# A change to a kernel

A Trainium2 kernel in raw Bass. Each change is traced through the code before it is run; then its result is given, and at the end why.

## The inputs

From the reference program:

~~~python
D_MODEL = 1024
BATCH = 1
SEQ = 256
DEPTH = 1
DEC_BATCH = 8
DEC_SEQ = 4
PAST_LEN = 256
PAGE_SIZE = 128
N_HEADS = 8
HEAD_DIM = D_MODEL // N_HEADS
N_KV_HEADS = 2
GROUP = N_HEADS // N_KV_HEADS
N_IDX_HEADS = 8
IDX_DIM = 64
TOPK_MAX = 256
Q_BLOCK = 128
D_CONV = D_MODEL
CONV_WIDTH = 31
N_SUBKEYS = 128
N_EXPERTS = N_SUBKEYS * N_SUBKEYS
PEER_HEADS = 8
PEER_KEY_DIM = 256
PEER_HALF = PEER_KEY_DIM // 2
PEER_TOPK = 16
PEER_CHUNK = 256
N_ADA = 6
EPS = 1e-6
NEG_INF = -1e30
SPLITS = (N_HEADS * HEAD_DIM, N_KV_HEADS * HEAD_DIM, N_KV_HEADS * HEAD_DIM,
          N_IDX_HEADS * IDX_DIM, IDX_DIM, N_IDX_HEADS, 2 * D_CONV, 2 * D_MODEL)
D_IN = sum(SPLITS)
F32 = jnp.float32
kernel_name = 'dsa_conformer_peer_adaln_decode_step'
~~~

The reference program's inputs, by name, type and shape:

~~~text
x_prompt: float32 [1, 256, 1024]
x_sample: float32 [8, 4, 1024]
cache_k: float32 [20, 128, 2, 128]
cache_v: float32 [20, 128, 2, 128]
cache_idx_k: float32 [20, 128, 64]
state_conv: float32 [8, 30, 1024]
page_table: int32 [8, 2]
c_prompt: float32 [1, 1024]
c_sample: float32 [8, 1024]
w_ada: float32 [1024, 6144]
b_ada: float32 [6144]
g_norm1: float32 [1024]
g_norm2: float32 [1024]
w_in: float32 [1024, 6216]
g_q: float32 [128]
g_k: float32 [128]
w_o_attn: float32 [1024, 1024]
w_dw: float32 [31, 1024]
b_dw: float32 [1024]
ln_g: float32 [1024]
ln_b: float32 [1024]
w_conv_out: float32 [1024, 1024]
w_out: float32 [1024, 1024]
w_q_peer: float32 [1024, 2048]
sub_keys1: float32 [128, 128]
sub_keys2: float32 [128, 128]
u_emb: float32 [16384, 1024]
v_emb: float32 [16384, 1024]
~~~

## The kernel

This version passes the check below. Parts that the changes do not touch are left out, as marked.

~~~python
from contextlib import ExitStack
import numpy as np
import concourse.bass as bass
from concourse import mybir
P = 128
D = 1024
KC = D // P
TP, NSEQ, TD = 256, 8, 4
TS = NSEQ * TD
T = TP + TS
NQ = TP // P
NT = NQ + 1
NG = 1 + NSEQ
H, KV = 8, 2
HG = H // KV
IH, ID = 8, 64
CW = 31
LEFT = CW - 1
PAGE, NPAGES = 128, 2
PAST = PAGE * NPAGES
PROMPT_TOPK = TP // 4
SAMPLE_TOPK = (PAST + TD) // 4
NSUB, PH, PTOP = 128, 8, 16
# ... lines 24 to 26 left out
R = 4
ADA_COLS = 512
NGRP = 6 * D // ADA_COLS
NFIRST = 2 * D // ADA_COLS
# ... lines 31 to 42 left out
TILE, NLIN = {}, NFIRST * R
# ... lines 44 to 48 left out
CW_ADA = 32
# ... lines 50 to 74 left out
POS = {("ada", g, s): i * R + s for i, g in enumerate(FIRST) for s in range(R)}
LOADS = [g * R + s for g in FIRST for s in range(R)]
for key in PLAN:
    if key[0] not in ("v", "turn"):
        POS[key] = len(LOADS)
        LOADS.append(at_of(key))
# ... lines 81 to 92 stand in the diff
    return 16 * ((pos - NWIDE) // R + 1)
def slot_of(c):
    return (NRING + c) % R
def loads_before(c):
    return (NRING + c - NWIDE) // R
BANKED = [key for key in PLAN if key[0] not in ("conv_a", "ada")]
NBANK = 2
# ... lines 100 to 108 left out
STAGES = [("conv_a", "conv_g", "ki", "qi", "k", "q", "gate_a", "gate_b"), ("conv_out",), ("attn_out",), ("out",), ("peer_q",)]
CUT = [key for key in PLAN if any(key[0] in kinds for kinds in STAGES) and key not in (("conv_a", 0), ("conv_g", 0))]
# ... lines 111 to 113 left out
QK = [("k", n) for n in range(KV)] + [("q", n) for n in range(H)]
# ... lines 115 to 123 left out
def build(nc, a):
    f32, f32r, bf16 = mybir.dt.float32, mybir.dt.float32r, mybir.dt.bfloat16
    i32, u32 = mybir.dt.int32, mybir.dt.uint32
    ALU, ACT, AX = mybir.AluOpType, mybir.ActivationFunctionType, mybir.AxisListType
    with ExitStack() as ctx:
        def sb(name, *shape, dt=f32):
            return ctx.enter_context(nc.sbuf_tensor(name, [P] + list(shape), dt))
        def sem(name):
            return ctx.enter_context(nc.semaphore(name))
# ... lines 133 to 138 left out
        NBIG = NSUB * T
        big = sb("big", NBIG)
        with ExitStack() as before_gates:
# ... lines 142 to 145 left out
            scl = sb_early("scl", 2, KC, NG)
            ident = sb_early("ident", P)
            ones = sb_early("ones", P)
# ... lines 149 to 155 stand in the diff
            def take(self, *shape, dt=None):
                n = int(np.prod(shape))
                v = self.tensor[:, self.at:self.at + n]
                self.at += n
                assert self.at <= self.size, (self.at, self.size)
                if dt is not None:
                    v = v.bitcast(dt)
                names = "abcd"[:len(shape)]
                if len(shape) > 1:
                    v = v.rearrange(f"p ({' '.join(names)}) -> p {' '.join(names)}",
                                    **{c: s for c, s in zip(names[1:], shape[1:])})
                return v
# ... lines 168 to 208 left out
        rz.at = z_at
# ... lines 210 to 220 left out
        s_q = rz.take(KV, NSEQ, H * TD)
# ... lines 222 to 225 left out
        r1.at = m_at
# ... lines 227 to 245 left out
        ri.at = i_at
# ... lines 247 to 249 left out
        late = Region(big, NBIG)
# ... lines 251 to 257 left out
        va = late.take(NT, 2 * PH, PTOP)
        ix = late.take(NT, 2 * PH, PTOP, dt=u32)
        cand = sc.rearrange("p t (h c) k -> p t h (c k)", c=2)
        tv = late.take(NT, PH, PTOP)
        tj = late.take(NT, PH, PTOP, dt=u32)
        tab_u = late.take(2, NT, PH * PTOP, dt=u32)
        tsel = late.take(NT, 3, PH * PTOP)
# ... lines 265 to 303 stand in the diff
        iota_ps = ps[7][:, 0:P]
        conv_ps = pa[3][:, :].rearrange("p (k t) -> p k t", t=TP)
# ... lines 306 to 311 left out
        wide_loaded = [sem(f"wide_loaded{n}") for n in range(NWIDE)]
# ... lines 313 to 319 left out
        u_done = sem("u_done")
        bank_done = sem("bank_done")
        o_done = sem("o_done")
        hi_ready = sem("hi_ready")
        lo_ready = sem("lo_ready")
        hi_used = sem("hi_used")
        act_stored = [sem(f"act_stored{s}") for s in range(2)]
        act_loaded = [sem(f"act_loaded{s}") for s in range(2)]
# ... lines 328 to 334 stand in the diff
        y_scaled = sem("y_scaled")
        y_odd = sem("y_odd")
        s_unfolded = sem("s_unfolded")
# ... lines 338 to 350 left out
        w_hi = sem("w_hi")
        w_lo = sem("w_lo")
# ... lines 353 to 367 left out
        zeroed = sem("zeroed")
# ... lines 369 to 410 left out
        normed = sem("normed")
        turned = sem("turned")
        turned_copied = sem("turned_copied")
# ... lines 414 to 420 stand in the diff
        s_exped = sem("s_exped")
        s_normed = sem("s_normed")
        s_back = sem("s_back")
# ... lines 424 to 436 left out
        top_exp = sem("top_exp")
        picks = sem("picks")
        picks_turned = sem("picks_turned")
# ... lines 440 to 446 stand in the diff
        y_out = sem("y_out")
        stored = sem("stored")
        dve_step = sem("dve_step")
# ... lines 450 to 453 left out
        def _(sp):
            def load(n, slot):
                sp.dma_start(ring[:, slot, :], a["stream"][n]).then_inc(tile_loaded[slot], 16)
            def load_page(n):
                page = sp.value_load(pages[0:1, n:n + 1], min_val=0, max_val=a["cache_k"].shape[0] - 1)
                for dst, src in ((cache_i[0:ID, n], "cache_i"), (cache_i[ID:P, n], "cache_i"),
                                 (cache_k[:, n].rearrange("p v n -> p (v n)"), "cache_k"), (cache_v[:, n], "cache_v")):
                    sp.dma_start(dst, a[src][bass.ds(page, 1)].rearrange("o p n -> (o p) n")).then_inc(cache_in, 16)
            for n, at in enumerate(LOADS):
                if n < NWIDE:
                    sp.dma_start(wide_tiles[:, n], a["stream"][at]).then_inc(wide_loaded[n], 16)
                    continue
                if n >= NWIDE + R:
                    sp.wait_ge(tile_done, n - R + 1)
# ... lines 468 to 471 left out
                late = n - POS["attn_out", 2]
                if 0 <= late < 2 * R:
                    sp.wait_ge(s_mixed, 1)
                    sp.dma_start(late_tiles[:, late], a["stream"][LATE[late]]).then_inc(late_loaded[late], 16)
                if n == POS["conv_out", 0]:
                    sp.wait_ge(qk_ready, len(QK))
                    sp.wait_ge(act_evac, ACT_EVAC["v", NT - 1])
                    sp.dma_start(a["kT"], kT).then_inc(stored, 16)
                    sp.dma_start(a["v_prompt"], vtok[:, 0:NQ, 0:KV * P]).then_inc(stored, 16)
                    sp.dma_start(a["v_sample"], vtok[0:TS, NQ, 0:KV * P]).then_inc(stored, 16)
                    sp.dma_start(a["kiT"], ki[0:ID]).then_inc(stored, 16)
            for c in range(R):
                sp.wait_ge(tile_done, NRING + c - R + 1)
                load(NLIN + c, slot_of(c))
            def load_expert(c, n):
                sp.wait_ge(hi_ready, c + 1)
                sp.wait_ge(lo_ready, c + 1)
                sp.dma_start(ring[:, slot_of(n), :],
                             a["stream"][bass.ds(c + (NLIN + R), 1)].rearrange("o p n -> (o p) n"))\
                    .then_inc(tile_loaded[slot_of(n)], 16)
            def u_turn(g):
# ... lines 493 to 527 stand in the diff
                if k == KC - 2:
                    sp.wait_ge(s_scaled, 2)
                    sp.dma_start(a["yT"][:, :, TP:T], ye[:, :, TP:T]).then_inc(stored, 16)
                sp.dma_start(a["yT"][:, k:k + 2, 0:TP], ye[:, k:k + 2, 0:TP]).then_inc(stored, 16)
            sp.wait_ge(stored, 16 * 9)
        @block.gpsimd
        def _(pool):
            pool.dma_start(pages[0:1, :], a["pages"]).then_inc(pages_in, 16)
            nc.gpsimd.memset(cs, 0.0).then_inc(zeroed, 1)
            nc.gpsimd.memset(ones[:, :], 1.0).then_inc(zeroed, 1)
            nc.gpsimd.memset(eps, EPS).then_inc(zeroed, 1)
            nc.gpsimd.memset(zp[:, :, 0:LEFT], 0.0).then_inc(zeroed, 1)
            nc.gpsimd.memset(pick_head, 0.0).then_inc(zeroed, 1)
            pool.wait_ge(zeroed, 5)
            nc.gpsimd.memset(pick_head[:, len(QK) - 1:len(QK)], 1.0).then_inc(zeroed, 1)
            def low_tile(n):
# ... lines 544 to 546 left out
                nc.gpsimd.tensor_tensor(split[:, n % 2, 1], ring[:, POS[CUT[n]] % R, :], split[:, n % 2, 0].bitcast(f32),
                                        ALU.subtract).then_inc(lin_lo, 1)
# ... lines 549 to 558 left out
            for n in range(NHEAD - 2):
                low_tile(n)
                if n in (6, 9):
                    part = slice((n - 6) // 3 * KC // 2, ((n - 6) // 3 + 1) * KC // 2)
                    pool.dma_start(v_w[:, part], a["v_w"][:, part]).then_inc(vw_in, 16)
                if n == 12:
                    for dst, src in ((dist_w, "dist"), (causal_w, "causal")):
                        pool.dma_start(dst, a[src]).then_inc(mask_in, 16)
# ... lines 567 to 573 left out
            add_chunk(KC - 1)
            low_tiles(("gate_a",))
# ... lines 576 to 582 stand in the diff
            for k in range(KC):
                pool.wait_ge(rhs_hi, KC + k + 1)
                nc.gpsimd.tensor_tensor(rhs_other[:, 1, k * T:(k + 1) * T], y[:, k],
                                        rhs_other[:, 0, k * T:(k + 1) * T].bitcast(f32), ALU.subtract).then_inc(rhs_lo, 1)
            pool.wait_ge(lin_lo, CUT.index(("attn_out", 0)))
            for kind in ("attn_out", "out"):
                low_tiles((kind,))
# ... lines 590 to 595 left out
            def cut_low(c, n, used, value=None):
# ... lines 597 to 599 left out
                nc.gpsimd.tensor_tensor(split[:, (n + ODD) % 2, 1], ring[:, slot_of(n), :], split[:, (n + ODD) % 2, 0].bitcast(f32),
                                        ALU.subtract).then_inc(lo_ready, 1)
            for n in range(R):
                cut_low(n, n, *((u_done, n - 1) if n >= 2 else (tile_done, NRING)) if n else (tile_done, NRING - 1))
            with pool.Fori(1, NSUB // R) as g:
                for n in range(R):
# ... lines 606 to 638 stand in the diff
                    nc.gpsimd.tensor_tensor(picked, picked, gate2[:, :, 1:NG].unsqueeze(3).to_broadcast([P, KC, NSEQ, TD]),
                                            ALU.mult).then_inc(s_scaled, 1)
                    pool.wait_ge(s_scaled, 1)
                    nc.gpsimd.tensor_tensor(ye[:, :, TP:T], dtmp.rearrange("p (k c) -> p k c", c=TS), xe[:, :, TP:T],
                                            ALU.add).then_inc(s_scaled, 1)
        @block.scalar
        def _(eng):
# ... lines 646 to 648 left out
            def root(value):
                eng.wait_ge(stats, value)
                nc.scalar.activation(rstd, stb[:, 0:T], ACT.Sqrt, bias=eps, scale=1.0 / D).then_inc(stat_r, 1)
            eng.dma_start(cT, a["cT"]).then_inc(c_in, 16)
            eng.dma_start(x[:, :, :], a["xT"]).then_inc(inputs, 16)
            for dst, src in ((ident[:, :], "ident"), (iota_f, "iota"), (gnorm[:, :, :], "gnorm"), (badaT, "badaT")):
                eng.dma_start(dst, a[src]).then_inc(consts, 16)
            eng.wait_ge(c_in, 16)
            eng.wait_ge(zeroed, 1)
            nc.scalar.activation(cs[:, :, 0:NG], cT, ACT.Sigmoid).then_inc(c_sig, 1)
            square_all(x, inputs, 16)
            eng.wait_ge(zeroed, 6)
# ... lines 661 to 680 left out
            def cut_tile(key):
                n, at = CUT.index(key), POS[key]
# ... lines 683 to 693 left out
            for key in HEAD:
                kind, m = key[:2]
                if kind not in ("v", "turn", "ada"):
                    at = POS[key] + 1
# ... lines 698 to 708 left out
                elif kind == "conv_g":
                    eng.wait_ge(tile_done, POS[key] + 1)
                    nc.scalar.activation(sig[:, m], lin[BANK[key]][:, 0:T], ACT.Sigmoid).then_inc(sig_ready, 1)
                    if m in (1, 2):
                        part = slice((m - 1) * KC // 2, m * KC // 2)
# ... lines 714 to 723 left out
                elif kind == "v":
                    eng.wait_ge(v_done, m + 1)
                    rows = tokens(m)[1]
# ... lines 727 to 768 left out
            for par in range(2):
                cols = slice(par * 128, par * 128 + 128)
# ... lines 771 to 775 left out
            for n in range(KC):
                cut_tile(CUT[NHEAD + KC + n + 1])
                if n == 0:
                    for k in range(KC):
                        eng.wait_ge(y_normed, k + 1)
                        nc.scalar.activation(y[:, k], y[:, k], ACT.Silu, bias=cvec[:, 2, k:k + 1],
                                             scale=cvec[:, 1, k:k + 1]).then_inc(conv_ready, 1)
# ... lines 783 to 894 left out
            def turn(g, tokens4, behind=None, at=0):
                for n in range(R):
                    m = (n + 1) % R
                    cut_high(g * R + (n + 1), m, g * 16 + (first_of(m) + 16 * ((n + 1) // R)))
                    eng.wait_ge(u_done, g * R + (n + 1))
                    eng.wait_ge(act_stored[n % 2], g * 64 + 32 * (n // 2))
                    nc.scalar.activation(act[:, n % 2], ps[n % 2][:, 0:T], ACT.Gelu_apprx_tanh).then_inc(gelued, 1)
                    if behind and n == at:
                        behind()
                    if tokens4:
                        for pair in range(2):
                            eng.wait_ge(hot_used, g * (2 * R) + (2 * (n - BEFORE) + pair + 1))
                            both = ps[2 + 2 * (n % 2) + pair][:, :].rearrange("p (t a i) -> p a i t", t=2, a=2)
                            nc.scalar.activation(gate_mat[:, :, bass.ds(g * (4 * R) + (4 * (n - BEFORE) + 2 * pair), 2)],
                                                 both[:, 0], ACT.Copy).then_inc(gate_high, 1)
# ... lines 910 to 916 left out
            with eng.Fori(SOFTMAX // R + 1, TURN // R) as g:
                turn(g, False)
            for n in range(3):
                eng.wait_ge(picks_turned, n + 1)
                nc.scalar.activation(parts[:, n].bitcast(f32r) if n == 2 else parts[:, n], pa[n][:, 0:TP], ACT.Copy)\
                    .then_inc(picks_copied, 1)
            turn(TURN // R, False)
            with eng.Fori(BEFORE // R, (BEFORE + MIXED) // R) as g:
# ... lines 925 to 957 stand in the diff
        @block.vector
        def _(dve):
            V = nc.vector
            steps = [0]
            def step(ins):
                steps[0] += 1
                ins.then_inc(dve_step, 1)
            def settle(back=0):
                dve.wait_ge(dve_step, steps[0] - back)
# ... lines 967 to 976 left out
            def sum_chunks(dst, src):
                V.tensor_reduce(dst, src[:, :, :].rearrange("p k t -> p t k"), AX.X, ALU.add).then_inc(chunk_sums, 1)
# ... lines 979 to 986 left out
            for half in range(2):
                ks = slice(half * CG, (half + 1) * CG)
                dve.wait_ge(mod_turned, half + 1)
                scale, shift = (pa[half][:, i * P:(i + 1) * P].rearrange("p (c g) -> p c g", g=CW_ADA)[:, :, 0:NG]
# ... lines 991 to 1008 left out
            for k in range(KC):
                cols = slice(k * T, (k + 1) * T)
# ... lines 1011 to 1022 left out
            for slot in range(first_tap(KC - 1) + CW):
# ... lines 1024 to 1026 left out
                for k in range(KC):
# ... lines 1028 to 1031 left out
                    if j == 0:
# ... lines 1033 to 1035 left out
                        ins = V.tensor_scalar(acc, zp[:, k, 0:TP], w, cvec[:, 0, k:k + 1], ALU.mult, ALU.add)
                    else:
                        settle(steps[0] - last_tap[k])
                        ins = V.scalar_tensor_tensor(acc if j < CW - 1 else y[:, k, 0:TP], zp[:, k, j:j + TP], w, acc,
# ... lines 1040 to 1047 left out
            samples = y[:, :, TP:T].rearrange("p k (b t) -> p k b t", t=TD)
# ... lines 1049 to 1076 left out
            for n in range(NQ * IH):
# ... lines 1078 to 1082 left out
                if h == 0:
                    ins = V.tensor_scalar(acc, relu[:, n % 2, 0:keys], w, None, ALU.mult)
                else:
                    dve.wait_ge(idx_used, n)
                    ins = V.scalar_tensor_tensor(acc, relu[:, n % 2, 0:keys], w, acc, ALU.mult, ALU.add)
# ... lines 1088 to 1092 left out
                if QK_AT <= n < QK_AT + len(QK):
                    m = n - QK_AT
                    kind, i = QK[m]
# ... lines 1096 to 1150 left out
            settle()
            for t in range(NQ):
                keys = P * (t + 1)
# ... lines 1154 to 1160 stand in the diff
                                q[:, heads, TP:T].rearrange("p h (b t) -> p b h t", t=TD), QK_SCALE, None, ALU.mult)\
                    .then_inc(s_q_ready, 1)
            V.tensor_copy(s_of[0:TS].rearrange("p (b h t) -> p b h t", h=H, t=TD),
# ... lines 1164 to 1169 left out
            def low_rhs(parts, src, k, stage, n=T):
                part = slice(k * T, k * T + n)
# ... lines 1172 to 1183 left out
            for n in range(NQ * H):
# ... lines 1185 to 1232 left out
                if n == 12:
                    dve.wait_ge(s_out_turned, 1)
                    for g in range(2):
                        for kv in range(KV):
# ... lines 1237 to 1239 left out
                            at = TP + g * TS // 2
# ... lines 1241 to 1374 left out
            for t in range(NT):
                step(V.reciprocal(gsum[:, t, 0:HEADS[t], 1], gsum[:, t, 0:HEADS[t], 1]))
            settle()
            for t in range(NT):
                V.tensor_tensor(tsel[:, t, 2, 0:HEADS[t] * PTOP].rearrange("p (h k) -> p h k", k=PTOP), tv[:, t, 0:HEADS[t]],
                                gsum[:, t, 0:HEADS[t], 1].unsqueeze(2).to_broadcast([P, HEADS[t], PTOP]), ALU.mult)\
                    .then_inc(picks, 1)
# ... lines 1382 to 1406 stand in the diff
                V.tensor_scalar(hot2[:, slot], iota_ps, parts[:, 1, col], None, ALU.is_equal)
                return V.scalar_tensor_tensor(hot1[:, slot], iota_ps.unsqueeze(1).to_broadcast([P, 2, P]),
                                              parts[:, 0, col], parts[:, 2:4, col].to_broadcast([P, 2, P]),
                                              ALU.is_equal, ALU.mult)
            def gate_sum(g, pair, odd):
                both = ps[2 + 2 * odd + pair][:, :].rearrange("p (t a i) -> p a i t", t=2, a=2)
                gates = gate_mat[:, :, bass.ds(g * 4 + 2 * pair, 2)]
                dve.wait_ge(gate_high, g * 2 + (pair + 1))
                V.tensor_tensor(gates, both[:, 1], gates, ALU.add).then_inc(gate_copied, 1)
# ... lines 1416 to 1426 left out
            with dve.Fori(1, MIXED // 2) as g:
                for odd in range(2):
                    token_pairs(g * 2 + odd, odd)
            for pair in range(2):
# ... lines 1431 to 1490 stand in the diff
                V.scalar_tensor_tensor(ye[:, k, 0:TP], ps[k][:, 0:TP], gate2[:, k, 0:1], xe[:, k, 0:TP], ALU.mult, ALU.add)\
# ... lines 1492 to 1498 stand in the diff
            for k in SHARED:
                dve.wait_ge(y_scaled, SHARED.index(k) + 1)
# ... lines 1501 to 1507 left out
        def _(pe):
            MM = nc.tensor.matmul
# ... lines 1510 to 1530 left out
            def free(n):
                if n < NBANK:
                    return
                kind, m = key = BANKED[n - NBANK]
# ... lines 1535 to 1549 left out
            def linear_cut(key, *halves):
                n = CUT.index(key)
                stage, = (i for i, kinds in enumerate(STAGES) if key[0] in kinds)
                first = n == 0 or CUT[n - 1][0] not in STAGES[stage]
# ... lines 1554 to 1609 left out
            def later_ada(key):
                kind, g, s = key
# ... lines 1612 to 1730 left out
            for n in range(NQ * H + 2):
# ... lines 1732 to 1762 left out
                if n in (0, 3):
                    g = n // 2
                    rows = slice(g * P, (g + 1) * P)
# ... lines 1766 to 1776 left out
                    for kv in range(KV):
                        for m in range(NPAGES + 1):
                            for i in range(4):
                                b = 4 * g + i
                                keys = cache_k[:, b * NPAGES + m, kv] if m < NPAGES else kT[:, kv, TP:T]
                                at = slice(m * P, (m + 1) * P) if m < NPAGES else slice(PAST, PAST + TS)
# ... lines 1783 to 1834 left out
            for n in range(2 * PH):
# ... lines 1836 to 1841 left out
                if n % 4 == 3:
                    pe.wait_ge(act_evac, ACT_EVAC["peer_q", n])
                    for t in range(NQ):
                        m = n // 4 * NQ + t
                        cols = tokens(t)[0]
# ... lines 1847 to 1884 left out
            for n in range(3):
                for t in range(NQ):
                    cols = tokens(t)[0]
# ... lines 1888 to 1891 left out
            def gate_tokens(q, n, pair, first=False):
                if not first:
                    pe.wait_ge(gate_copied, q * 2 + (pair - 3))
# ... lines 1895 to 1900 left out
            for n in range(R):
                scores(BEFORE + n, n, gates=lambda pair: gate_tokens(n, n, pair, n < 2))
            with pe.Fori(1, MIXED // R) as g:
                for n in range(R):
                    scores(g * R + (BEFORE + n), n, gates=lambda pair: gate_tokens(g * R + n, n, pair))
            with pe.Fori((BEFORE + MIXED) // R, NSUB // R) as g:
                for n in range(R):
                    scores(g * R + n, n)
# ... lines 1909 to 1919 stand in the diff
                    pe.wait_ge(lo_ready, c + (NSUB + 1))
                    for k in range(KC):
                        lower(k)
                        high(k).then_inc(bank_done, 1)
                        if k == 4:
                            samples()
                    return
                for k in (*range(2, KC), 0, 1) if first else range(KC):
                    if first and k == 0:
                        pe.wait_ge(gelued, NSUB)
                    ins = high(k)
                ins.then_inc(hi_used, 1)
                pe.wait_ge(lo_ready, c + (NSUB + 1))
                for k in range(KC):
# ... lines 1934 to 1944 stand in the diff
            with pe.Fori(1, NSUB // R - 1) as g:
                for n in range(R):
# ... lines 1947 to 1952 stand in the diff
    dist = (pos - s).astype(np.float32)[:, NQ - 1]
    slope = 2.0 ** (-8.0 * np.arange(1, H + 1) / H)
# ... lines 1955 to 2033 left out
~~~

## The check

Each version is built for the chip and then run in the instruction-level simulator with its race detector on. The run must end, and the outputs must be finite and agree with the reference within bounds. A version can fail by a data race, a semaphore race, a deadlock, NaN or inf, wrong values, a read of memory that it has not written, or a refusal by the build. The simulator fills memory that was never written with NaN and refuses most reads of bytes that still belong to an earlier tile. The race detector takes semaphore waits and drains, with what follows from them, as order. Queue order serves between TensorE's matmuls and transposes, except in the row-tile case below; on another engine it does not order a compute instruction's write after an earlier compute instruction's read, whatever the distance. It also counts as data races, when nothing orders them, two engines on one PSUM bank and 32-partition quadrant, reads included; two matmuls from different row tiles of one tiling mode into one bank and quadrant; and two Pool instructions in which different Q7 cores both read or both write the same 16 partitions, the cores being counted from each operand's start partition. A wait on an engine's compute instruction covers its earlier compute instructions. Most reads of SBUF or PSUM bytes last written under another tensor's name are refused, padding included.

## Change 1, to the kernel above

~~~diff
--- before.py
+++ after.py
@@ -81,12 +81,18 @@
 LATE = [TILE["ada", g] + s for g in range(NGRP - 2, NGRP) for s in range(R)]
 NRING = len(LOADS)
 assert NRING == NLIN - 2 * R and sorted(LOADS + LATE) == list(range(NLIN))
-MIXED = TP // 4
+TG = 2 * TS
+TW = T - TG
+MIXED = TW // 4
 BEFORE = 32
 SOFTMAX = 16
 TURN = BEFORE - R
 AFTER = NSUB - MIXED - BEFORE
 assert BEFORE % R == 0 and MIXED % R == 0 and AFTER % R == 0 and NSUB % R == 0
+EARLY = (BEFORE + MIXED) // R
+AGAIN = 3
+LEFT_OVER = NSUB // R - AGAIN * (AFTER // R)
+assert 0 < LEFT_OVER <= 2 and AGAIN * (AFTER // R) <= NSUB // R - 1
 NWIDE = 12
 assert NWIDE % R == 0 and NWIDE + R <= NFIRST * R
 def loaded(pos):
@@ -149,7 +155,7 @@
             iota = sb_early("iota", P, dt=bf16)
             gnorm = sb_early("gnorm", 2, KC)
             m_row2 = sb_early("m_row2", 2, P)
-        gate_mat = big[:, 0:NSUB * TP].rearrange("p (i t) -> p i t", t=TP)
+        gate_mat = big[:, 0:NSUB * TW].rearrange("p (i t) -> p i t", t=TW)
         class Region:
             def __init__(self, tensor, size):
                 self.tensor, self.size, self.at = tensor, size, 0
@@ -265,39 +271,40 @@
         gsum = late.take(NT, PH, 2)
         eq = late.take(PH * PTOP, PTOP)
         s_expert = late.take(2, TS)
-        assert late.at <= NSUB * TP
+        assert late.at <= NSUB * TW
         tail = Region(big, NBIG)
-        tail.at = NSUB * TP
-        rows_a = tail.take(2, D)
-        rows = [rows_a[:, 0], rows_a[:, 1], big[:, 18 * TP:18 * TP + D]]
-        NROW = len(rows)
-        s_sum = tail.take(D)
-        act_odd = tail.take(R, TP)
+        tail.at = NSUB * TW
+        NROW = 5
+        rows = tail.take(NROW, D)
+        s_sum = tail.take(2, D)
+        act_odd = tail.take(R, TW)
+        aside = rows[:, NROW - 1, 0:3 * P].rearrange("p (w n) -> p w n", n=P)
+        aside_u = aside.bitcast(u32)
         NHOT = 4
         parts = sb("parts", 4, TP)
         act = sb("act", 2, T)
         gate2 = sb("gate2", KC, NG)
         hot1 = sb("hot1", NHOT, 2, P, dt=f32r)
         hot2 = sb("hot2", NHOT, P, dt=f32r)
-        act_bs = [parts[:, :, :], act_odd]
+        act_bs = [parts[:, :, 0:TW], act_odd]
         qk_parts = rhs_other[:, 0, 0:2 * T].rearrange("p (a t) -> p a t", a=2)
         qk_place = rhs_other[:, 0, 2 * T:2 * T + len(QK)]
-        pick_at = sb("pick_at", 3, TS, dt=u32)
+        pick_at = sb("pick_at", 3, TG, dt=u32)
         pick_gate = pick_at[:, 2].bitcast(f32)
-        pick_act = sb("pick_act", TS)
+        pick_act = sb("pick_act", TG)
         fold = sb("fold", TS)
-        wr = rhs_parts[:, :, :].rearrange("p a n -> p (a n)")[:, 0:4 * TP].rearrange("p (s a t) -> p s a t", a=2, t=TP)
-        wr_first = hot1[:, 0:2].rearrange("p n a i -> p (n a i)").rearrange("p (a t) -> p a t", a=2)
+        wr = rhs_parts[:, :, :].rearrange("p a n -> p (a n)")[:, 0:4 * TW].rearrange("p (s a t) -> p s a t", a=2, t=TW)
+        wr_first = hot1[:, 0:2].rearrange("p n a i -> p (n a i)")[:, 0:2 * TW].rearrange("p (a t) -> p a t", a=2)
         end = Region(big, NBIG)
         xe = end.take(KC, T)
         ye = end.take(KC, T)
-        assert end.at <= 18 * TP
-        dtmp = s_sum[:, 0:KC * TS]
+        assert end.at <= 24 * TW
+        dtmp = rows[:, 0, 0:KC * TS]
         SHARED = (1, 3, 5)
-        y_low = parts[:, 0:len(SHARED)]
-        act_dram = nc.dram_tensor("act_dram", [P, NSUB, TP], f32, kind="Internal").ap()
-        s_act_dram = nc.dram_tensor("s_act_dram", [NSUB * P * TS, 1], f32, kind="Internal").ap()
-        s_act_rows = s_act_dram.rearrange("(c p t) o -> c p (t o)", p=P, t=TS)
+        y_low = parts[:, 0:len(SHARED), 0:TW]
+        act_dram = nc.dram_tensor("act_dram", [P, NSUB, TW], f32, kind="Internal").ap()
+        s_act_dram = nc.dram_tensor("s_act_dram", [NSUB * P * TG, 1], f32, kind="Internal").ap()
+        s_act_rows = s_act_dram.rearrange("(c p t) o -> c p (t o)", p=P, t=TG)
         x_dram = nc.dram_tensor("x_dram", [P, KC, T], f32, kind="Internal").ap()
         ps = [ctx.enter_context(nc.psum_tensor(f"ps{b}", [P, 512], f32)) for b in range(8)]
         lin, adab, stb, pa = ps[0:NBANK], ps[2], ps[3], ps[4:8]
@@ -328,7 +335,8 @@
         s_picked = sem("s_picked")
         s_weighted = sem("s_weighted")
         row_in = [sem(f"row_in{s}") for s in range(NROW)]
-        row_zero = sem("row_zero")
+        score_in = sem("score_in")
+        moved = wide_loaded[2 * R + 3]
         row_summed = sem("row_summed")
         s_folded = sem("s_folded")
         y_half = sem("y_half")
@@ -414,7 +422,6 @@
         mixed = sem("mixed")
         mixed_copied = sem("mixed_copied")
         s_sel_ready = sem("s_sel_ready")
-        s_q_zero = sem("s_q_zero")
         s_q_ready = sem("s_q_ready")
         s_rows = sem("s_rows")
         s_rowmax = sem("s_rowmax")
@@ -440,7 +447,6 @@
         picks_copied = sem("picks_copied")
         hot_ready = sem("hot_ready")
         gate_copied = sem("gate_copied")
-        gate_cut = sem("gate_cut")
         gate_high = sem("gate_high")
         gelued = sem("gelued")
         weighted = sem("weighted")
@@ -493,35 +499,47 @@
                 for n in range(R):
                     load_expert(g * R + n, n)
                     sp.wait_ge(gelued, g * R + (n + 1))
-                    sp.dma_start(act_dram[:, bass.ds(g * R + n, 1), :].rearrange("p o t -> p (o t)"), act[:, n % 2, 0:TP])\
+                    sp.dma_start(act_dram[:, bass.ds(g * R + n, 1), :].rearrange("p o t -> p (o t)"), act[:, n % 2, 0:TW])\
                         .then_inc(act_stored[n % 2], 16)
-                    sp.dma_start(s_act_rows[bass.ds(g * R + n, 1)].rearrange("o p t -> (o p) t"), act[:, n % 2, TP:T])\
+                    sp.dma_start(s_act_rows[bass.ds(g * R + n, 1)].rearrange("o p t -> (o p) t"), act[:, n % 2, TW:T])\
                         .then_inc(act_stored[n % 2], 16)
-            with sp.Fori(0, NSUB // R - 2) as g:
+            with sp.Fori(0, BEFORE // R) as g:
                 u_turn(g)
-            sp.wait_ge(gate_copied, 2 * MIXED)
-            for s in range(2):
-                sp.wait_ge(act_stored[s], 32 * (NSUB // 2 - R))
-            for b in range(2):
-                sp.dma_start(act_bs[b], act_dram[:, b * R:(b + 1) * R, :]).then_inc(act_loaded[b], 16)
-            with sp.Fori(NSUB // R - 2, NSUB // R) as g:
+            sp.wait_ge(s_picked, 6)
+            for part in range(4):
+                sp.dma_start(pick_at[part * TS:(part + 1) * TS, :, TS:TG], aside_u[P - TS:P, :, part * TS:(part + 1) * TS])\
+                    .then_inc(moved, 16)
+            with sp.Fori(BEFORE // R, EARLY) as g:
                 u_turn(g)
-            def v_turn(g, b):
-                sp.wait_ge(w_lo, g * R)
-                sp.dma_start(act_bs[b], act_dram[:, bass.ds(g * R + R, R), :]).then_inc(act_loaded[b], 16)
+            def load_again(j):
+                if j < 2:
+                    sp.wait_ge(gate_copied, 2 * MIXED)
+                else:
+                    sp.wait_ge(weighted, R * (j - 1))
+                for s in range(2):
+                    sp.wait_ge(act_stored[s], 32 * (R // 2) * (j + 1))
+                sp.dma_start(act_bs[j % 2], act_dram[:, j * R:(j + 1) * R, :]).then_inc(act_loaded[j % 2], 16)
+            for g in range(EARLY, NSUB // R):
+                for n in range(R):
+                    load_expert(g * R + n, n)
+                    sp.wait_ge(gelued, g * R + (n + 1))
+                    sp.dma_start(act_dram[:, g * R + n, :], act[:, n % 2, 0:TW]).then_inc(act_stored[n % 2], 16)
+                    sp.dma_start(s_act_rows[g * R + n], act[:, n % 2, TW:T]).then_inc(act_stored[n % 2], 16)
+                    if n:
+                        load_again((g - EARLY) * AGAIN + n - 1)
+            for n in range(R):
+                load_expert(NSUB + n, n)
+                if n < LEFT_OVER:
+                    load_again(NSUB // R - LEFT_OVER + n)
+            def v_turn(g):
                 for n in range(R):
                     load_expert(g * R + (NSUB + n), n)
-            for n in range(R):
-                load_expert(NSUB + n, n)
-            for s in range(2):
-                sp.wait_ge(act_stored[s], 32 * NSUB // 2)
-            with sp.Fori(0, 5) as g2:
-                v_turn(g2 * 2 + 1, 0)
-                v_turn(g2 * 2 + 2, 1)
+            with sp.Fori(1, 11) as g:
+                v_turn(g)
+            sp.wait_ge(w_lo, 24)
             sp.dma_start(xe, x_dram).then_inc(x_loaded, 16)
-            with sp.Fori(5, NSUB // (2 * R) - 1) as g2:
-                v_turn(g2 * 2 + 1, 0)
-                v_turn(g2 * 2 + 2, 1)
+            with sp.Fori(11, NSUB // R - 1) as g:
+                v_turn(g)
             for k in range(0, KC, 2):
                 sp.wait_ge(y_out, sum(n not in SHARED for n in range(k + 2)))
                 sp.wait_ge(y_odd, sum(n < k + 2 for n in SHARED))
@@ -576,7 +594,7 @@
             pool.wait_ge(y_prompt, KC)
             pool.wait_ge(y_sample, 1)
             pool.wait_ge(conv_stored, 32)
-            nc.gpsimd.memset(s_q, 0.0).then_inc(s_q_zero, 1)
+            nc.gpsimd.memset(s_q, 0.0).then_inc(zeroed, 1)
             for dst, src in ((alibi_past, "alibi_past"), (alibi_new[0:TS], "alibi_new"), (own[0:TS], "own")):
                 pool.dma_start(dst, a[src]).then_inc(attn_in, 16)
             low_tiles(("gate_b",))
@@ -606,33 +624,33 @@
                     cut_low(g * R + n, n, u_done, g * R + (n - 1))
             value_rows = a["stream"].rearrange("c p n -> (c p) n")
             def gather_row(j):
-                pool.indirect_dma_start(rows[j % NROW], None, value_rows,
+                pool.indirect_dma_start(rows[:, j % NROW], None, value_rows,
                                         bass.IndirectOffsetOnAxis(ap=pick_at[:, 0, j:j + 1], axis=0))\
                     .then_inc(row_in[j % NROW], 16)
             def gather_score(j):
                 pool.indirect_dma_start(pick_act[:, j:j + 1], None, s_act_dram,
                                         bass.IndirectOffsetOnAxis(ap=pick_at[:, 1, j:j + 1], axis=0))\
-                    .then_inc(row_in[j % NROW], 16)
+                    .then_inc(score_in, 16)
             pool.wait_ge(gate_copied, 2 * MIXED)
-            nc.gpsimd.memset(s_sum, 0.0).then_inc(row_zero, 1)
-            pool.wait_ge(s_picked, 3)
-            for j in range(2):
+            nc.gpsimd.memset(s_sum, 0.0).then_inc(zeroed, 1)
+            pool.wait_ge(moved, 16 * 5)
+            for j in range(NROW):
                 gather_row(j)
             for s in range(2):
                 pool.wait_ge(act_stored[s], 32 * NSUB // 2)
-            for j in range(TS):
-                if j == 2:
-                    pool.wait_ge(weighted, 18 + D // TP)
-                if j >= NROW:
+            for part in range(TG // R):
+                if part:
+                    pool.wait_ge(s_weighted, part)
+                for j in range(part * R, (part + 1) * R):
+                    gather_score(j)
+                for j in range(max(NROW, part * R + 1), min(TG, part * R + R + 1)):
                     pool.wait_ge(row_summed, j - NROW + 1)
-                if j >= 2:
                     gather_row(j)
-                gather_score(j)
             pool.wait_ge(x_loaded, 16)
             for i, k in enumerate(SHARED):
                 pool.wait_ge(y_scaled, i + 1)
                 pool.wait_ge(y_half, k + 1)
-                nc.gpsimd.tensor_tensor(ye[:, k, 0:TP], ye[:, k, 0:TP], y_low[:, i], ALU.add).then_inc(y_odd, 1)
+                nc.gpsimd.tensor_tensor(ye[:, k, 0:TW], ye[:, k, 0:TW], y_low[:, i], ALU.add).then_inc(y_odd, 1)
                 if i == 1:
                     pool.wait_ge(s_unfolded, 1)
                     picked = dtmp.rearrange("p (k b t) -> p k b t", b=NSEQ, t=TD)
@@ -925,33 +943,32 @@
                 turn(g, True)
             with eng.Fori((BEFORE + MIXED) // R, NSUB // R - 1) as g:
                 turn(g, False)
-            def high_weights(g, b, n, first=False):
-                eng.wait_ge(weighted, g * R + (n + 1))
+            def high_weights(c, n, first=False):
+                eng.wait_ge(weighted, c + 1)
                 if not first:
-                    eng.wait_ge(o_done, g * R + (n - 1))
+                    eng.wait_ge(o_done, c - 1)
                 dst = wr_first[:, 0] if first and n == 0 else wr[:, n % 2, 0]
-                nc.scalar.activation(dst, act_bs[b][:, n], ACT.Copy).then_inc(w_hi, 1)
-            turn(NSUB // R - 1, False, lambda: high_weights(0, 0, 0, True), R - 2)
-            def v_turn(g, b, first=False, last=False):
+                mine = gate_mat[:, c] if isinstance(c, int) else gate_mat[:, bass.ds(c, 1)].rearrange("p o t -> p (o t)")
+                nc.scalar.activation(dst, mine, ACT.Copy).then_inc(w_hi, 1)
+            turn(NSUB // R - 1, False, lambda: high_weights(0, 0, True), R - 2)
+            def v_turn(g, first=False, last=False):
                 for n in range(R):
                     if not first or n:
                         if first and n == 1:
                             eng.wait_ge(u_done, NSUB)
-                        high_weights(g, b, n, first and n < 2)
+                        high_weights(g * R + n, n, first and n < 2)
                     m = (n + 1) % R
                     if not (last and n == R - 1):
                         cut_high(g * R + (NSUB + n + 1), m, g * 16 + (first_of(m) + 16 * (NSUB // R + (n + 1) // R)))
             eng.wait_ge(u_done, NSUB)
-            v_turn(0, 0, first=True)
-            v_turn(1, 1)
-            with eng.Fori(1, NSUB // (2 * R) - 1) as g2:
-                v_turn(g2 * 2, 0)
-                v_turn(g2 * 2 + 1, 1)
-            v_turn(NSUB // R - 2, 0)
-            v_turn(NSUB // R - 1, 1, last=True)
+            v_turn(0, first=True)
+            v_turn(1)
+            with eng.Fori(2, NSUB // R - 1) as g:
+                v_turn(g)
+            v_turn(NSUB // R - 1, last=True)
             for i, k in enumerate(SHARED):
                 eng.wait_ge(bank_done, k + 1)
-                nc.scalar.activation(y_low[:, i], ps[k][:, TP:2 * TP], ACT.Copy, scale=gate2[:, k, 0:1]).then_inc(y_scaled, 1)
+                nc.scalar.activation(y_low[:, i], ps[k][:, TP:TP + TW], ACT.Copy, scale=gate2[:, k, 0:1]).then_inc(y_scaled, 1)
                 if i == 1:
                     eng.wait_ge(s_folded, 1)
                     nc.scalar.activation(dtmp, ps[0][:, 0:KC * TS], ACT.Copy).then_inc(s_unfolded, 1)
@@ -1154,7 +1171,7 @@
                 V.tensor_tensor(selb[:, t, 0:keys], selb[:, t, 0:keys], causal[t], ALU.add)\
                     .then_inc(sel_ready, 1)
             V.tensor_tensor(s_sel[0:TS], s_sel[0:TS], own[0:TS], ALU.add).then_inc(s_sel_ready, 1)
-            dve.wait_ge(s_q_zero, 1)
+            dve.wait_ge(zeroed, 7)
             for kv in range(KV):
                 heads = slice(kv * HG, (kv + 1) * HG)
                 V.tensor_scalar(s_q[:, kv].rearrange("p b (h t) -> p b h t", t=TD)[:, :, heads],
@@ -1382,25 +1399,35 @@
             dve.wait_ge(late_mod, 1)
             step(V.scalar_tensor_tensor(s_expert[:, 0], tsel[:, NQ, 0, 0:TS], float(NSUB), tsel[:, NQ, 1, 0:TS], ALU.mult,
                                         ALU.add))
+            part = slice(P - TS, P)
+            theirs = eq.rearrange("p n a -> p (n a)")[part, P:3 * P].rearrange("p (w n) -> p w n", w=2)
+            step(V.scalar_tensor_tensor(theirs[:, 0], tsel[part, NQ - 1, 0], float(NSUB), tsel[part, NQ - 1, 1], ALU.mult,
+                                        ALU.add))
             step(V.tensor_reduce(fold[:, :], ident[:, :].rearrange("p (g t) -> p t g", t=TS), AX.X, ALU.add))
             settle()
             step(V.tensor_tensor(eq.rearrange("p n a -> p (n a)")[:, 0:TS], fold[:, :], iota[:, 0:TS], ALU.mult))
             settle()
             step(V.tensor_reduce(gsum[:, NQ, 0, 0:1], eq.rearrange("p n a -> p (n a)")[:, 0:TS], AX.X, ALU.add))
             settle()
-            step(V.tensor_scalar(s_expert[:, 1], s_expert[:, 0], float(TS), gsum[:, NQ, 0, 0:1], ALU.mult, ALU.add))
-            V.tensor_copy(pick_gate, tsel[:, NQ, 2, 0:TS]).then_inc(s_picked, 1)
+            step(V.tensor_scalar(s_expert[:, 1], s_expert[:, 0], float(TG), gsum[:, NQ, 0, 0:1], ALU.mult, ALU.add))
+            V.tensor_copy(pick_gate[:, 0:TS], tsel[:, NQ, 2, 0:TS]).then_inc(s_picked, 1)
             step(V.tensor_scalar(s_expert[:, 0], s_expert[:, 0], float((NLIN + NSUB) * P), None, ALU.add))
+            step(V.tensor_scalar(theirs[:, 1], theirs[:, 0], float(TG), gsum[part, NQ, 0, 0:1], ALU.mult, ALU.add))
+            settle()
+            step(V.tensor_scalar(s_expert[:, 1], s_expert[:, 1], float(TS), None, ALU.add))
+            step(V.tensor_scalar(theirs[:, 0], theirs[:, 0], float((NLIN + NSUB) * P), None, ALU.add))
             settle()
             for w in range(2):
-                V.tensor_copy(pick_at[:, w], s_expert[:, w]).then_inc(s_picked, 1)
+                V.tensor_copy(pick_at[:, w, 0:TS], s_expert[:, w]).then_inc(s_picked, 1)
+                V.tensor_copy(aside_u[part, w], theirs[:, w]).then_inc(s_picked, 1)
+            V.tensor_copy(aside[part, 2], tsel[part, NQ - 1, 2]).then_inc(s_picked, 1)
             step(V.tensor_copy(iota_ps, iota[:, :]))
             settle()
             dve.wait_ge(picks_copied, 3)
             step(V.tensor_tensor(gate2[:, :, :], mod[:, 5], badaT[:, 5 * KC:6 * KC].unsqueeze(2).to_broadcast([P, KC, NG]),
                                  ALU.add))
-            V.tensor_tensor(parts[:, 3], pa[2][:, 0:TP], parts[:, 2], ALU.subtract).then_inc(gate_cut, 1)
-            dve.wait_ge(gate_cut, 1)
+            step(V.tensor_tensor(parts[:, 3], pa[2][:, 0:TP], parts[:, 2], ALU.subtract))
+            settle()
             settle()
             def one_hot(token, slot):
                 col = bass.ds(token, 1)
@@ -1431,60 +1458,51 @@
                 dve.wait_ge(hot_used, 2 * (MIXED - 1) + pair + 1)
                 gate_sum(MIXED - 1, pair, 1)
             dve.wait_ge(gate_copied, 2 * MIXED)
-            def weights(g2, b, n):
-                dve.wait_ge(act_loaded[b], g2 * 16 + 16)
-                V.tensor_tensor(act_bs[b][:, n], act_bs[b][:, n],
-                                gate_mat[:, bass.ds(g2 * (2 * R) + (b * R + n), 1)].rearrange("p o t -> p (o t)"),
-                                ALU.mult).then_inc(weighted, 1)
-            def low(c, b, n, first=False):
+            def weights(c):
+                j, n = divmod(c, R)
+                dve.wait_ge(act_loaded[j % 2], 16 * (j // 2 + 1))
+                V.tensor_tensor(gate_mat[:, c], gate_mat[:, c], act_bs[j % 2][:, n], ALU.mult).then_inc(weighted, 1)
+            for c in range(NSUB - R * LEFT_OVER):
+                weights(c)
+            def low(c, n, first=False):
                 dve.wait_ge(w_hi, c + 1)
                 both = wr_first if first else wr[:, n % 2]
-                V.tensor_tensor(both[:, 1], act_bs[b][:, n], both[:, 0].bitcast(f32), ALU.subtract).then_inc(w_lo, 1)
+                mine = gate_mat[:, c] if isinstance(c, int) else gate_mat[:, bass.ds(c, 1)].rearrange("p o t -> p (o t)")
+                V.tensor_tensor(both[:, 1], mine, both[:, 0].bitcast(f32), ALU.subtract).then_inc(w_lo, 1)
             def value_low(c, n, used, value):
                 dve.wait_ge(hi_ready, c + (NSUB + 1))
                 dve.wait_ge(used, value)
                 V.tensor_tensor(split[:, (n + ODD) % 2, 1], ring[:, slot_of(n), :], split[:, (n + ODD) % 2, 0].bitcast(f32),
                                 ALU.subtract).then_inc(lo_ready, 1)
-            def scale_pick(j, turn, slot):
-                col = bass.ds(j, 1)
-                dve.wait_ge(row_in[slot], turn * 32 + 32)
-                V.tensor_tensor(pick_act[:, col], pick_act[:, col], pick_gate[:, col], ALU.mult).then_inc(s_weighted, 1)
-            def add_row(j, slot):
-                dve.wait_ge(s_weighted, j + 1)
-                if not isinstance(j, int) or j:
+            def scale_picks(part):
+                cols = slice(part * R, (part + 1) * R)
+                dve.wait_ge(score_in, 16 * R * (part + 1))
+                V.tensor_tensor(pick_act[:, cols], pick_act[:, cols], pick_gate[:, cols], ALU.mult).then_inc(s_weighted, 1)
+            def add_row(j):
+                slot, total = j % NROW, s_sum[:, j // TS]
+                dve.wait_ge(row_in[slot], 16 * (j // NROW + 1))
+                dve.wait_ge(s_weighted, j // R + 1)
+                if j:
                     dve.wait_ge(row_summed, j)
-                V.scalar_tensor_tensor(s_sum, rows[slot], pick_act[:, bass.ds(j, 1)], s_sum, ALU.mult, ALU.add)\
+                V.scalar_tensor_tensor(total, rows[:, slot], pick_act[:, j:j + 1], total, ALU.mult, ALU.add)\
                     .then_inc(row_summed, 1)
-            ADDS = (1, 4, 6)
-            def v_turns(g2, first=False, last=False, sparse=None, adds=ADDS):
+            SPARSE = {1: 4, 2: 5, 3: 5, 4: 4, 5: 5, 6: 5, 7: 4, 8: 5, 9: 5, 10: 4, 11: 5, 12: 5, 13: 4, 14: 4}
+            ADDS = {4: (0, 2, 4, 6), 5: (0, 2, 3, 5, 7)}
+            assert sum(SPARSE.values()) == TG
+            dve.wait_ge(zeroed, 8)
+            j = 0
+            for g in range(NSUB // (2 * R)):
                 for i in range(2 * R):
-                    b, n = divmod(i, R)
-                    c = g2 * (2 * R) + i
-                    if first and i == 0:
-                        weights(g2, 0, 0)
-                    low(c, b, n, first and i == 0)
-                    slot = adds.index(i) if sparse is not None and i in adds else None
-                    if slot is not None:
-                        scale_pick(sparse * NROW + slot, sparse, slot)
-                    if i + 1 < 2 * R:
-                        weights(g2, (i + 1) // R, (i + 1) % R)
-                    elif not last:
-                        weights(g2 + 1, 0, 0)
-                    value_low(c, n, *((u_done, NSUB) if first and i < 2 else (o_done, c - 1)))
-                    if slot is not None:
-                        add_row(sparse * NROW + slot, slot)
-            SPARSE, TURNS = 3, TS // NROW
-            v_turns(0, first=True)
-            with dve.Fori(1, SPARSE) as g2:
-                v_turns(g2)
-            dve.wait_ge(row_zero, 1)
-            v_turns(SPARSE, sparse=0)
-            with dve.Fori(SPARSE + 1, SPARSE + TURNS) as g2:
-                v_turns(g2, sparse=g2 - SPARSE)
-            v_turns(SPARSE + TURNS, sparse=TURNS, adds=ADDS[:TS % NROW])
-            with dve.Fori(SPARSE + TURNS + 1, NSUB // (2 * R) - 1) as g2:
-                v_turns(g2)
-            v_turns(NSUB // (2 * R) - 1, last=True)
+                    c = g * (2 * R) + i
+                    low(c, i % R, c == 0)
+                    value_low(c, i % R, *((u_done, NSUB) if c < 2 else (o_done, c - 1)))
+                    if c < R * LEFT_OVER:
+                        weights(NSUB - R * LEFT_OVER + c)
+                    if g in SPARSE and i in ADDS[SPARSE[g]]:
+                        if j % R == 0:
+                            scale_picks(j // R)
+                        add_row(j)
+                        j += 1
             dve.wait_ge(x_loaded, 16)
             def first_half(k):
                 dve.wait_ge(bank_done, k + 1)
@@ -1492,7 +1510,7 @@
                     .then_inc(y_half, 1)
             def second_half(k):
                 dve.wait_ge(y_half, k + 1)
-                V.scalar_tensor_tensor(ye[:, k, 0:TP], ps[k][:, TP:2 * TP], gate2[:, k, 0:1], ye[:, k, 0:TP], ALU.mult,
+                V.scalar_tensor_tensor(ye[:, k, 0:TW], ps[k][:, TP:TP + TW], gate2[:, k, 0:1], ye[:, k, 0:TW], ALU.mult,
                                        ALU.add).then_inc(y_out, 1)
             first_half(0)
             second_half(0)
@@ -1909,11 +1927,11 @@
             def outputs(c, n, first=False, last=False):
                 v = [split[:, (n + ODD) % 2, part].rearrange("p (k m) -> p k m", m=P) for part in range(2)]
                 w = wr_first if first else wr[:, n % 2]
-                w_both = w.rearrange("p a t -> p (a t)")
                 def high(k):
-                    return MM(ps[k][:, 0:2 * TP], v[0][:, k], w_both, start=first, stop=last)
+                    out = ps[k][:, :].rearrange("p (a t) -> p a t", a=2)[:, :, 0:TW]
+                    return MM(out, v[0][:, k], w, start=first, stop=last)
                 def lower(k):
-                    return MM(ps[k][:, 0:TP], v[1][:, k], w[:, 0], start=False, stop=False)
+                    return MM(ps[k][:, 0:TW], v[1][:, k], w[:, 0], start=False, stop=False)
                 pe.wait_ge(hi_ready, c + (NSUB + 1))
                 pe.wait_ge(w_lo, c + 1)
                 if last:
@@ -1934,11 +1952,14 @@
                     ins = lower(k)
                 ins.then_inc(o_done, 1)
             def samples():
-                pe.wait_ge(row_summed, TS)
                 pe.wait_ge(y_out, 1)
                 for k in range(KC):
-                    ins = MM(ps[0][:, k * TS:(k + 1) * TS], s_sum[:, k * P:(k + 1) * P], fold[:, :], start=True, stop=True)
+                    ins = MM(ps[0][:, k * TS:(k + 1) * TS], s_sum[:, 0, k * P:(k + 1) * P], fold[:, :], start=True, stop=True)
                 ins.then_inc(s_folded, 1)
+            def prompt_rows():
+                pe.wait_ge(row_summed, TG)
+                for k in range(KC):
+                    MM(ps[k][:, TW:TP], s_sum[:, 1, k * P:(k + 1) * P], fold[:, :], start=False, stop=False)
             pe.wait_ge(gate_copied, 2 * MIXED)
             for n in range(R):
                 outputs(n, n, first=n == 0)
@@ -1947,6 +1968,8 @@
                     outputs(g * R + n, n)
             for n in range(R):
                 outputs(NSUB - R + n, n, last=n == R - 1)
+                if n == 0:
+                    prompt_rows()
 def constants():
     p, s = np.arange(P), np.arange(TP)
     pos = (np.arange(NQ)[None, :] * P + p[:, None])[:, :, None]
~~~

### Trace

1. Hunks in order.
- Constants: TG=64, TW=224, MIXED=56, AFTER=40, EARLY=22, AGAIN=3, LEFT_OVER=32-30=2. Both new asserts hold (0<2<=2, 30<=31).
- `gate_mat` narrows to 128 rows of 224 words.
- Tail of `big`: five `rows`, two `s_sum`, `act_odd`, `aside` in row 4; `pick_at` and `pick_act` widen to 64; `wr`, `wr_first`, `y_low`, `act_dram` and `s_act_dram` are resized, and `dtmp` moves to row 0.
- Semaphores: `score_in` and two `row_in` are new, `row_zero`, `s_q_zero` and `gate_cut` go, and `moved` is `wide_loaded[11]`.
- SP: `pick_at` moves, `load_again`, new loops. Pool: memset counts, gathers, `ye` width.
- ACT: `high_weights` reads `gate_mat`. DVE: expert indices for 32 prompt tokens, weights in place, unrolled value loop.
- PE: 2x224 outputs, `prompt_rows`.

2. Space. `tail.at` = 28672; rows take it to 33792, `s_sum` to 35840, `act_odd` to 36736, under 36864. `end` needs 4608 <= 24*224 = 5376. `wr` needs 896 words where 1024 were used; `wr_first` uses 448 of 512. SBUF grows 96+32 words, 512 bytes. The full SBUF sum and `late.at` have left-out terms; printed `late` takes sum to 6384 words. Semaphores change by +3 and -3.

3. Prompt indices. Partition 96+t of tile 1 is token 224+t. `theirs` = expert, and `gsum[part, NQ]` is p%32 = t, so `theirs[:, 1]` = expert*64+t. Stored `act[:, TW:T]` has the prompt tokens in columns 0..31 and samples in 32..63; `s_expert[:, 1]` gets +32 after a settle. Largest index is 2^20-1, exact in fp32. Do in-place updates race? `theirs[:, 0]` is read for `theirs[:, 1]`, then `settle()`, then rewritten. The read of `s_expert[:, 0]` before its in-place add has no settle between, and it is the same pair of instructions as in the earlier version, which passed with that order; the distance between them is unchanged.

4. Moving picks. `s_picked` receives 1 + 2*2 + 1 = 6 and SP waits 6. Part q moves picks q*32..q*32+31 to partitions q*32+t, matching `fold[p,t]` = 1 for p%32==t. `moved` holds 16 from the wide load plus 4*16 = 80, and Pool waits 16*5 = 80, the full total, so no partial DMA count can meet it. Row 4 is gathered only after it, so `aside` is safe afterwards. `aside` lies at words 32768..33151 of `big`, written earlier than the old tail was; older tenants of those bytes are in left-out lines.

5. Does SP waiting for `s_picked` at turn 8 deadlock? SP has loaded tiles through c=35 and stored acts through 31. DVE increments `s_picked` before it waits `picks_copied`, and the picks precede the one-hots for c=32. Nothing printed in that path needs c=36. `gate_cut` is replaced by a step and `settle()`, which still orders `parts[:, 3]`.

6. `load_again`. At g=22, n=1..3 it handles j=0,1,2; at g=31 it ends with j=29. It needs stores through c=4j+3, value 64(j+1) per parity. Several stores share the semaphore, so could later increments fill the count? ACT waits `act_stored` for all earlier same-parity stores before each Gelu, and SP waits `gelued` for c=89 at j=0, so c<=87 has landed. At j=29, c=127 is current and c<=125 has landed. For j=30, c<=123 is needed; for j=31 the wait is 2048, all increments. Buffer reuse: `weighted >= R*(j-1)` means chunk j-2 is consumed; j=2 waits 4, j=31 waits 120. Buffer 0 also needs `gate_copied` 112, after the last `parts` read by DVE.

7. DVE weights 0..119 need j<=29, all issued in the U phase, and the U phase needs no DVE work beyond `weighted` up to 112. At c=0, `value_low(0)` comes before `weights(120)`, which waits `act_loaded[0]` = 256; SP issues j=30 after lo_ready 129, raised by that `value_low`. At c=4, `weights(124)` needs j=31, issued after lo_ready 130 from c=1. No cycle.

8. ACT reads `gate_mat[:, c]` after `weighted >= c+1`; c=0 is also after `gate_copied`, so `wr_first` over `hot1` is free. `wr[:, n%2]` at c waits o_done c-1. The last row, c=127, is weighted at DVE trip 7. `xe` lands on rows up to 10 after `w_lo >= 24`, which follows both readers.

9. `zeroed`: 5 memsets, the sixth, `s_q` seventh, `s_sum` eighth in printed lines; waits are 7 and 8. Both memset waits remain on the consumers.

10. Gathers. Rows 0..4 are issued up front. Part 0 gathers scores 0..3 and no rows; part 1 waits s_weighted 1, then scores 4..7, rows 5..8 with row_summed 1..4; part 15 gathers rows 61..63. DVE at j=4 runs `scale_picks(1)`, waiting score_in 128, issued before Pool's row waits. At j=8, part 2 scores need row_summed 4 and s_weighted 2, both already given. Does sharing `score_in` let a later gather stand in? Part p+1 scores are issued only after s_weighted p+1, which follows the full count of part p. Slot j%5 is rewritten after row_summed j-4, the add of j-5. SPARSE sums to 56+8 = 64, ending at c=118.

11. PSUM. `high` writes columns 0..223 and 256..479. The first one uses start=True. The Trainium skill's PSUM page states that it clears bits over the whole 2 KiB bank on the written quadrants, so columns 224..255 are clear. `prompt_rows` with start=False then overwrites them once per bank. The old data from gates or scores does not leak in. Its stop=False is harmless on the chip, as that page says `last_mm` has no observable effect on hardware; in every bank the last `high`, with stop=True, comes after it. It waits row_summed 64; DVE reaches that at c=118, while PE waits only after c=124. No cycle.

12. Tail. `first_half` reads ps[k][:,0:TP], all written; the second half adds 224 columns. `samples()` lost its row_summed wait, but `prompt_rows` on PE already waited 64. `dtmp` now covers row 0: ACT writes it after `s_folded`, which follows that wait, so every reader of the row has finished. ps[0] is cleared only after y_out 1. Pool and ACT widths of `y_low` agree at 224.

13. Nothing printed fails. The riskiest accesses are the fresh columns ps[k][:, 224:256], closed by the whole-bank clear of the first `high`, and the early reads of acts, closed by ACT's `act_stored` waits. The residue is unseen: the early write of `aside` over older bytes of `big`, and the SBUF and `late` totals. The forecast is a pass.

Verdict before the run: it passes the check (chance of passing: 77 in 100).

### Result

The version passed the check. It also gave the right result on a Trainium2 chip.

## Why change 1 passed

A near version failed with a data race:

~~~text
RaceCondition: Single-core race (core 0)
READ(big) without proper synchronization with prior op WRITE(big) which is DVE instruction #956, but this READ is only synchronized with DVE instructions through #955.
Prior Instruction I-5612 : DVE TensorScalarPtr wait:S[dve_step]>=689 out=[dt.float32@big_set+3565104:[[36864, 32], [1, 128]]] in=[dt.float32@big_set+3564160:[[36864, 32], [1, 128]], 128, dt.float32@big_set+3564288:[[36864, 32], [1, 128]]] op0=AluOpType.mult reverse0=False op1=AluOpType.add reverse1=False apply_transpose=False is_tensor_scalar_addr=False is_scalar_tensor_tensor=True is_tensor_tensor_scan=False negate_second_output=False  update:S[dve_step]++1
[cut]
~~~

From that version to this one (the hunks that bear on the fault; 14 others are left out):

~~~diff
--- before.py
+++ after.py
@@ -534,6 +530,6 @@
             for n in range(R):
                 load_expert(NSUB + n, n)
-            for j in range(NSUB // R - LEFT_OVER, NSUB // R):
-                load_again(j)
+                if n < LEFT_OVER:
+                    load_again(NSUB // R - LEFT_OVER + n)
             def v_turn(g):
                 for n in range(R):
@@ -1404,14 +1400,14 @@
             step(V.scalar_tensor_tensor(s_expert[:, 0], tsel[:, NQ, 0, 0:TS], float(NSUB), tsel[:, NQ, 1, 0:TS], ALU.mult,
                                         ALU.add))
-            step(V.tensor_reduce(fold[:, :], ident[:, :].rearrange("p (g t) -> p t g", t=TS), AX.X, ALU.add))
-            settle()
-            step(V.tensor_tensor(eq.rearrange("p n a -> p (n a)")[:, 0:TS], fold[:, :], iota[:, 0:TS], ALU.mult))
-            settle()
-            step(V.tensor_reduce(gsum[:, NQ, 0, 0:1], eq.rearrange("p n a -> p (n a)")[:, 0:TS], AX.X, ALU.add))
-            settle()
             part = slice(P - TS, P)
             theirs = eq.rearrange("p n a -> p (n a)")[part, P:3 * P].rearrange("p (w n) -> p w n", w=2)
             step(V.scalar_tensor_tensor(theirs[:, 0], tsel[part, NQ - 1, 0], float(NSUB), tsel[part, NQ - 1, 1], ALU.mult,
                                         ALU.add))
+            step(V.tensor_reduce(fold[:, :], ident[:, :].rearrange("p (g t) -> p t g", t=TS), AX.X, ALU.add))
+            settle()
+            step(V.tensor_tensor(eq.rearrange("p n a -> p (n a)")[:, 0:TS], fold[:, :], iota[:, 0:TS], ALU.mult))
+            settle()
+            step(V.tensor_reduce(gsum[:, NQ, 0, 0:1], eq.rearrange("p n a -> p (n a)")[:, 0:TS], AX.X, ALU.add))
+            settle()
             step(V.tensor_scalar(s_expert[:, 1], s_expert[:, 0], float(TG), gsum[:, NQ, 0, 0:1], ALU.mult, ALU.add))
             V.tensor_copy(pick_gate[:, 0:TS], tsel[:, NQ, 2, 0:TS]).then_inc(s_picked, 1)
~~~

The weakest place is the new pair on `theirs`. `theirs[:, 0]` is written by a Vector instruction and read by the one that makes `theirs[:, 1]`. Queue order does not cover this. The Trainium skill's VectorE page says the DRAIN does not make a same-engine read-after-write safe. Here the write stands before the `fold` reduce, so three `settle()` calls follow it before the read.

In the near version the write stood after the last of those calls. Only the `s_expert[:, 1]` step, the `pick_gate` copy and the in-place `s_expert[:, 0]` step lay between it and the reader. The message names the writer: I-5612, mult then add, 32 partitions by 128 columns. Its offset 3565104 is 96*36864 + 26160, partition 96, which fits `theirs[:, 0]`. The reader was synchronized only through #955, one short of #956. The reader is cut from the message and is likely the `theirs[:, 1]` step.

The near version also issued both leftover `load_again` calls after all four `load_expert(NSUB + n, n)`. The fourth waits `lo_ready` 132. DVE would stop at c=0 in `weights(120)` with `lo_ready` at 129, which looks like a deadlock (not run). `if n < LEFT_OVER` issues j=30 after 129.

In PSUM, the first `start=True` clears the whole bank's bits, so columns 224..255 are overwritten.

The trace in hindsight. Step 3 came closest to the deciding place. It checked the later rewrite of `theirs[:, 0]` but not its write before the read, which the three `settle()` calls order, and step 13 ranked other accesses as riskiest. Step 7 did close the deadlock: `load_again` for j=30 follows `lo_ready` 129, for j=31 follows 130. Step 3 rested the `s_expert[:, 0]` write-after-read on the earlier version's pass; the simulator run accepted it without showing what orders it. Step 2 left the SBUF and `late` totals open and step 4 the older tenants under `aside`; both rested on left-out lines, and the pass settles them for the checker. The separate chip run gave the right result.

To carry over. When a new Vector instruction is slotted into a chain of `step` and `settle()`, check that a `settle()` stands between its write and the first read of it, not only before a later rewrite. When loads are queued behind waits on a consumer, check that the consumer does not need them first.
